# A change to a kernel

A Trainium2 kernel in Tile for eight cores. Each change is traced through the code before it is run; then its result is given, and at the end why.

## The inputs

From the reference program:

~~~python
D_MODEL = 1024
BATCH = 1
SEQ = 512
DEPTH = 2
MEM_LEN = 256
NORM_EPS = 1e-6
RWKV_HEADS = 8
RWKV_HEAD_DIM = 64
RWKV_WIDTH = RWKV_HEADS * RWKV_HEAD_DIM
DECAY_LORA = 64
ICLR_LORA = 64
GATE_LORA = 128
RWKV_IN = 3 * RWKV_WIDTH + 2 * DECAY_LORA + 2 * ICLR_LORA + GATE_LORA
RWKV_SPLITS = [RWKV_WIDTH, 2 * RWKV_WIDTH, 3 * RWKV_WIDTH,
               3 * RWKV_WIDTH + 2 * DECAY_LORA,
               3 * RWKV_WIDTH + 2 * DECAY_LORA + 2 * ICLR_LORA]
SGU_WIDTH = D_MODEL // 2
SGU_GROUPS = 4
SGU_GROUP_DIM = SGU_WIDTH // SGU_GROUPS
SGU_CHUNK = 128
AB_IN = RWKV_IN + 2 * SGU_WIDTH
AB_OUT = RWKV_WIDTH + SGU_WIDTH
DIFF_HEADS = 8
DIFF_HEAD_DIM = 64
DIFF_V_DIM = 2 * DIFF_HEAD_DIM
DIFF_QK_WIDTH = DIFF_HEADS * 2 * DIFF_HEAD_DIM
DIFF_V_WIDTH = DIFF_HEADS * DIFF_V_DIM
DIFF_IN = 2 * DIFF_QK_WIDTH + DIFF_V_WIDTH
Q_BLOCK = 128
CROSS_HEADS = 4
CROSS_HEAD_DIM = D_MODEL // CROSS_HEADS
D_FF = 2816
CONV_WIDTH = 3
N_EVEN = (DEPTH + 1) // 2
N_ODD = DEPTH // 2
~~~

The reference program's inputs, by name, type and shape, before any split over the cores:

~~~text
x: bfloat16 [1, 512, 1024]
mem: bfloat16 [1, 256, 1024]
mem_norm: bfloat16 [1024]
mix_norm: bfloat16 [2, 1024]
cross_norm: bfloat16 [2, 1024]
ffn_norm: bfloat16 [2, 1024]
ab_w_in: bfloat16 [1, 1024, 2944]
ab_shift_prev: bfloat16 [1, 1920]
ab_shift_next: bfloat16 [1, 1920]
rwkv_w0: bfloat16 [1, 2, 512]
rwkv_w2: bfloat16 [1, 2, 64, 512]
rwkv_a0: bfloat16 [1, 2, 512]
rwkv_a2: bfloat16 [1, 2, 64, 512]
rwkv_g2: bfloat16 [1, 128, 512]
rwkv_k_k: bfloat16 [1, 512]
rwkv_k_a: bfloat16 [1, 512]
rwkv_r_k: bfloat16 [1, 8, 64]
rwkv_out_gain: bfloat16 [1, 8, 64]
sgu_v_gain: bfloat16 [1, 512]
sgu_w_s: bfloat16 [1, 4, 128, 128]
sgu_b: bfloat16 [1, 4, 128]
ab_w_out: bfloat16 [1, 1024, 1024]
diff_w_in: bfloat16 [1, 1024, 3072]
diff_q_gain: bfloat16 [1, 64]
diff_k_gain: bfloat16 [1, 64]
diff_lambda_q1: bfloat16 [1, 64]
diff_lambda_k1: bfloat16 [1, 64]
diff_lambda_q2: bfloat16 [1, 64]
diff_lambda_k2: bfloat16 [1, 64]
diff_out_gain: bfloat16 [1, 128]
diff_w_out: bfloat16 [1, 1024, 1024]
cross_wq: bfloat16 [2, 1024, 1024]
cross_wkv: bfloat16 [2, 1024, 2048]
cross_q_gain: bfloat16 [2, 256]
cross_k_gain: bfloat16 [2, 256]
cross_wo: bfloat16 [2, 1024, 1024]
ffn_w_up: bfloat16 [2, 1024, 5632]
ffn_conv_w: bfloat16 [2, 3, 5632]
ffn_conv_b: bfloat16 [2, 5632]
ffn_w_down: bfloat16 [2, 2816, 1024]
~~~

## The kernel

This version passes the check below. Parts that the changes do not touch are left out, as marked.

~~~python
import math
import numpy as np
import concourse.bass as bass
from concourse import mybir
from concourse.kernels.custom_comms import mesh
DBG = None
F32 = mybir.dt.float32
F16 = mybir.dt.float16
I32 = mybir.dt.int32
BF = mybir.dt.bfloat16
ACT = mybir.ActivationFunctionType
OP = mybir.AluOpType
AX = mybir.AxisListType
G8 = [list(range(8))]
EPS = 1e-6
# ... lines 16 to 19 left out
def _consts():
# ... lines 21 to 25 left out
    ist = (i[:, None] == t[None, :]).astype(np.float32)
    comb = (i[:, None] == i[None, :]).astype(np.float32) / 1024.0
# ... lines 28 to 37 left out
    I, T = i[:, None], i[None, :]
# ... lines 39 to 49 left out
def kernel(tc, ins, outs):
# ... lines 51 to 57 left out
    V, S, P, T = nc.vector, nc.scalar, nc.gpsimd, nc.tensor
# ... lines 59 to 61 left out
    def tt(e, out, a, b, op):
        return e.tensor_tensor(out=out, in0=a, in1=b, op=op)
    def stt(out, a, s, b, o0, o1):
        V.scalar_tensor_tensor(out=out, in0=a, scalar=s, in1=b, op0=o0, op1=o1)
    def ts(e, out, a, s1, s2, o0, o1=None):
        if o1 is None:
            e.tensor_scalar(out=out, in0=a, scalar1=s1, scalar2=None, op0=o0)
        else:
            e.tensor_scalar(out=out, in0=a, scalar1=s1, scalar2=s2, op0=o0, op1=o1)
    def act(out, in_, f, **kw):
        return S.activation(out=out, in_=in_, func=f, **kw)
# ... lines 73 to 88 left out
    HS = (slice(0, 64), slice(64, 128))
    h3 = lambda ap: ap.rearrange("p (h c) -> p h c", c=64)
    MW = (128, 128, 96)
    with tc.sbuf_pool(name="cst", bufs=1) as cp, tc.sbuf_pool(name="wts", bufs=6) as wp:
# ... lines 93 to 98 left out
        def rstd_steps(out, ss, scale, eps, q=""):
# ... lines 100 to 121 left out
        xcur = cp.tile([128, 512], F32, name="xcur")
# ... lines 123 to 125 left out
        pp = pp_cm.__enter__()
        def ps(name="ps"):
            return pp.tile([128, 512], F32, name=name, tag="ps")
        def pt2(name="pt"):
            return pp.tile([128, 512], F32, name=name, tag="pt", bufs=2)
        def pf(name="pf"):
            return pp.tile([128, 512], F32, name=name, tag="pf", bufs=3)
        def pfb(name="pf"):
            return pp.tile([128, 1024], BF, name=name, tag="pf", bufs=3)
# ... lines 135 to 138 left out
        id32 = cp.tile([128, 128], F32, name="id32")
# ... lines 140 to 203 left out
        for hf in range(2):
# ... lines 205 to 237 left out
        xres = cp.tile([128, 512], BF, name="xres")
        for hf in range(2):
# ... lines 240 to 247 left out
        ist, comb = c32[:, 0:64], c32[:, 64:192]
        mY, mI, mX = c32[:, 192:256], c32[:, 256:320], c32[:, 320:384]
        cb = lambda j: c32[:, 384 + j:385 + j]
        id16 = c16[:, 0:128]
# ... lines 252 to 268 left out
        xresT = cp.tile([128, 8, 64], BF, name="xresT")
        rs0 = [rp.tile([66, 1], F32, name=f"rs{hf}") for hf in range(2)]
        ssx = [rp.tile([66, 1], F32, name=f"ss{hf}") for hf in range(2)]
        def hprep(hf, steps=()):
# ... lines 273 to 321 left out
        def dz(t_, n, c=512):
            for _ in range(n):
                T.matmul(t_[:, 0:c], wu_[:, 0:128], wu_[:, 0:c], start=True, stop=True, skip_group_check=True)
# ... lines 325 to 360 left out
        def half(zt, hf):
            return lambda i: zt[:, 2 * hf + i, :, :]
# ... lines 363 to 401 left out
        def quad(terms, n=64, dn=0):
            pd = [ps("qA"), ps("qB")]
            dz(pd[0], dn)
            def mm(d, h):
# ... lines 406 to 415 left out
        def ev2(dst, pd, first=S):
# ... lines 417 to 430 left out
        def quadc(lhs, rhs):
            pd = [ps("qA"), ps("qB")]
            def mm(d, h):
# ... lines 434 to 481 left out
        pks = ps("pks")
# ... lines 483 to 490 left out
        S.copy(kS[:], ptk[:])
        tt(P, q2[:], q2[:], kkr[:], OP.mult)
# ... lines 493 to 497 left out
        kb_ = lambda q: kss[:, q * 4:q * 4 + 4].unsqueeze(2).broadcast_to([128, 4, 64])
# ... lines 499 to 504 left out
        tt(P, h3(b_[:]), h3(q2[:]), kss[:].unsqueeze(2).broadcast_to([128, 8, 64]), OP.mult)
        zr_ = zt_()
        pzr0 = zmm(w_r, 2, pf, 0)
        aT = trans("aT", "arc0", at_, (S.copy, S.copy), 5)
        pzr1 = zmm(w_r, 2, pf, 2)
        bT = trans("bT", "s23", bt_, (S.copy, V.tensor_copy))
        kd = big("kd", "s12")
        mA = act(kd[:], tha[:], ACT.Copy, bias=-1.0)
        tt(P, kd[:], kd[:], kaH[:], OP.mult)
        atn = big("atn", "s15b")
        for q in range(2):
            P.tensor_copy(nm(atn)[:, q], pm(at_)[:, q])
        Y, X, Tst = big("Y", "s1"), big("X", "s2"), big("Tst", "s3b")
        Mk, Mrb, Mrk = big("Mk", "s4"), big("Mrb", "s5"), big("Mrk", "s6")
        b4 = lambda m_: m_.unsqueeze(1).broadcast_to([128, 4, 64])
# ... lines 520 to 524 left out
        for g in range(2):
            tt(V, h3(Xh[:, G4[g]]), h3(pxx[g][:, 0:256]), b4(mX), OP.mult)
            mD = tt(V, h3(Y[:, G4[g]]), h3(pyy[g][:, 0:256]), b4(mY), OP.mult)
            S.copy(Yh[:, G4[g]], Y[:, G4[g]])
            Th[g] = rp.tile([128, 256], F16, name="Th", tag="Th", bufs=3)
            tt(P, h3(Tst[:, G4[g]]), h3(Y[:, G4[g]]), b4(ist), OP.add)
            P.tensor_copy(Th[g][:], Tst[:, G4[g]])
# ... lines 532 to 538 left out
        mix_b(mix_a(pzr0, 2, 0), half(zr_, 0))
        mix_b(mix_a(pzr1, 2, 2), half(zr_, 1))
# ... lines 541 to 560 left out
        def transg(name, tag, src):
            o = big(name, tag)
            for g, e in enumerate((S.copy, V.tensor_copy)):
                p_ = pf("ptr")
                for u in range(2):
                    T.transpose(p_[:, u * 128:u * 128 + 128], src[:, (2 * g + u) * 128:(2 * g + u) * 128 + 128], id32[:])
# ... lines 567 to 569 left out
        def quadcg(lhs, rhs):
            pd = [pf("qA"), pf("qB")]
            for h in range(4):
                for d in range(2):
                    for q in range(2):
                        c = h * 128 + d * 64
                        T.matmul(pd[q][HS[d], h * 64:h * 64 + 64], lhs[HS[q], c:c + 64], rhs[HS[q], c:c + 64], start=True, stop=True)
                yield
            return pd
        def masked(dst, pd, m):
            for g in range(2):
                tt(V, h3(dst[:, G4[g]]), h3(pd[g][:, 0:256]), b4(m), OP.mult)
        def ztrg(zt):
            p_ = pf("ptm")
            for i in range(4):
                T.transpose(p_[:, i * 128:i * 128 + 128], zt[:, i, :, :].rearrange("p a t -> p (a t)"), id32[:])
# ... lines 586 to 592 left out
        mix_b(mix_a(pzv0, 2, 8), half(zv_, 0))
        iaD.__exit__(None, None, None)
        kT_ = [None]
        def memtr():
# ... lines 597 to 601 left out
            for q in range(2):
                m32 = rp.tile([128, 4, 128], F32, name="m32", tag=("gt3", "s2")[q])
                tt(V, m32[:], pm_[:, q * 512:q * 512 + 512].rearrange("p (k t) -> p k t", k=4),
                   VB[:, o_mem + q * 4:o_mem + q * 4 + 4].unsqueeze(2).broadcast_to([128, 4, 128]), OP.mult)
                S.copy(mT[0][:, q * 4:q * 4 + 4, :], m32[:])
                tt(P, mT[1][:, q * 4:q * 4 + 4, :], m32[:], mT[0][:, q * 4:q * 4 + 4, :], OP.subtract)
        def pkv():
            p_ = pf("pkv")
            for k in range(8):
                T.matmul(p_[:], mT[0][:, k, :], w_kv[:, k, :], start=(k == 0), stop=False, skip_group_check=True)
                yield
            for k in range(8):
                T.matmul(p_[:, 0:256], mT[1][:, k, :], w_kv[:, k, 0:256], start=False, stop=(k == 7), skip_group_check=True)
                if k % 2:
                    yield
            act(junk[:, 0:256], p_[:, 0:256], ACT.Square, accum_out=kss2[:], scale=mss[:])
# ... lines 618 to 621 left out
        def gen_1():
            pz = yield from zmg(w_v, 2, 2)
            mix_b(mix_a(pz, 2, 10), half(zv_, 1))
# ... lines 625 to 629 left out
            ts(V, cqk[:], cqk[:], 1.0 / 16, None, OP.mult)
            act(junk[:], memt[:], ACT.Square, accum_out=mss[:])
# ... lines 632 to 635 left out
            tt(P, bh_[:], b_[:], eD[:], OP.mult)
            tt(P, kh_[:], kd[:], eD[:], OP.mult)
            yield from memtr()
            p_ = yield from ztrg(zv_)
            S.copy(vS[:], p_[:])
# ... lines 641 to 643 left out
            tt(P, h3(dW[:]), h3(eE[:]), ist.unsqueeze(1).broadcast_to([128, 8, 64]), OP.mult)
            pd = yield from quadcg(kT_[0], aT)
            masked(Mk, pd, mY)
            marks.add("a")
        def gen_1b():
# ... lines 649 to 651 left out
            S.copy(rS[:], p_[:])
            for q in range(2):
                tt(V, pm(rtp)[:, q], nm(rS)[:, q], nm(eP)[:, q], OP.mult)
            tt(P, rt_[:], rS[:], eP[:], OP.mult)
        GC = math.sqrt(2 / math.pi)
        def gelu2(dst, src, n, t1, t2):
            act(t1, src, ACT.Square)
            ts(P, t1, t1, 0.044715, 1.0, OP.mult, OP.add)
# ... lines 660 to 665 left out
        wsT = rp.tile([128, 4, 64], BF, name="wsT")
        vnh = [big(f"vnh{j}", f"vnh{j}", F16) for j in range(2)]
        def gen_2():
# ... lines 669 to 677 left out
            tt(V, us[:].rearrange("p (i t) -> p i t", i=4), pu_[:, 0:256].rearrange("p (i t) -> p i t", i=4),
               rsb[:, 1:65].unsqueeze(1).broadcast_to([128, 4, 64]), OP.mult)
            g1, g2 = gt()
            gelu2(u2[:], us[:], 256, g1[:, 0:256], g2[:, 0:256])
        def gen_sv():
# ... lines 683 to 685 left out
            S.copy(wsT[:], pwt[:, 0:256].rearrange("p (g t) -> p g t", g=4))
            pv_ = pf("psv")
            yield
            for k in range(8):
                for j in range(2):
                    for hf in range(2):
                        T.matmul(pv_[HS[hf], :], hh[j][:, k, 1 + 65 * hf:65 + 65 * hf], w_sv[:, k, :],
# ... lines 693 to 700 left out
            act(gt3[:], v2[:], ACT.Square, accum_out=vss[:])
            rstd(vss[:], vss[:], 0.25 / 512, EPS, "g")
            ts(V, vss[:], vss[:], 0.5, None, OP.mult)
            vn = big("vn", "gt2")
            ts(V, vn[:], v2[:], vss[:], None, OP.mult)
            S.copy(vnh[0][:], vn[:])
            tt(P, vnh[1][:], vn[:], vnh[0][:], OP.subtract)
        def gen_3():
# ... lines 709 to 715 left out
            tt(V, sT[:], pss[:, 0:256].rearrange("p (g t) -> p g t", g=4),
               VB[:, o_sg:o_sg + 4].unsqueeze(2).broadcast_to([128, 4, 64]), OP.mult)
            tt(V, sT[:], sT[:], bB[:], OP.add)
            stt(sT[:], sT[:], 0.5, u2[:].rearrange("p (g t) -> p g t", g=4), OP.mult, OP.mult)
            S.copy(catT[0][:, 4:8, :], sT[:])
# ... lines 721 to 724 left out
        def gen_vc():
            pvc = pfb("pvc")
            for m in range(3):
                T.transpose(pvc[0:MW[m], m * 16:m * 16 + 16], crow[:, m * 128:m * 128 + MW[m]], idb[0:16, 0:16])
            for m in range(3):
                V.tensor_copy(VC[0:MW[m], m, :], pvc[0:MW[m], m * 16:m * 16 + 16])
                for l in range(2):
                    ts(V, VC[0:MW[m], m, l * 8 + 4:l * 8 + 8], VC[0:MW[m], m, l * 8 + 4:l * 8 + 8], 0.5, None, OP.mult)
            tt(V, dqk[:], VB[:, o_dq:o_dq + 1], VB[:, o_dq + 1:o_dq + 2], OP.mult)
            ts(V, dqk[:], dqk[:], 0.125, None, OP.mult)
            ts(V, ogn[:], VB[:, o_do:o_do + 1], 1.0 - LI, None, OP.mult)
            yield
        def gen_4():
            pkt = pf("pkt")
            for dt in range(2):
                T.transpose(pkt[:, dt * 128:dt * 128 + 128], kn[:, dt * 128:dt * 128 + 128], id32[:])
# ... lines 741 to 744 left out
            P.tensor_copy(kvm[:, 0:256], k32[:])
            tt(P, kvm[:, 256:512], k32[:], kvm[:, 0:256], OP.subtract)
        def gen_r():
# ... lines 748 to 751 left out
            pd = yield from quadcg(bT, rT)
            masked(Mrb, pd, mI)
            pd = yield from quadcg(kT_[0], rT)
            masked(Mrk, pd, mI)
# ... lines 756 to 759 left out
        def gen_g():
            sg = rp.tile([128, 64], F32, name="sg")
            act(sg[:], zl[:, 2, :], ACT.Tanh, scale=0.5)
            ts(V, sg[:], sg[:], 0.5, 0.5, OP.mult, OP.add)
# ... lines 764 to 767 left out
            tt(P, rkd[:], rS[:], bcB[:, 2, :], OP.mult)
            tt(P, rkd[:], rkd[:], kd[:], OP.mult)
            bon = rp.tile([128, 8], F32, name="bon")
            V.tensor_reduce(out=bon[:], in_=h3(rkd[:]), axis=AX.X, op=OP.add)
            for _ in range(4):
                yield
            pg = pf("pg")
            for j in range(2):
                for hf in range(2):
                    T.matmul(pg[HS[hf], 0:256], sgh[:, j, :], lw2[:, 2, hf * 256:hf * 256 + 256], start=(j == 0), stop=(j == 1))
            yield
            S.copy(gS[:], pg[:, 0:256])
            tt(P, gg[:], gS[:], bcG[:], OP.mult)
            pbn = pf("pbn")
            for hf in range(2):
                T.matmul(pbn[HS[hf], 0:4], ist, bon[:, hf * 4:hf * 4 + 4], start=True, stop=True)
            yield
            for hf in range(2):
                tt(V, h3(bvg[HS[hf], :]), h3(vS[HS[hf], G4[hf]]), pbn[HS[hf], 0:4].unsqueeze(2).broadcast_to([64, 4, 64]), OP.mult)
            tt(P, bvg[:], bvg[:], gS[:], OP.mult)
# ... lines 788 to 803 left out
        def fill(n):
            for _ in range(n):
# ... lines 806 to 810 left out
        def mmx(pd, lhs, rhs, co, d, l0, r0, st=True):
            def go():
                T.matmul(pd[HS[d], co:co + 64], lhs[HS[d], l0:l0 + 64], rhs[HS[d], r0:r0 + 64], start=st, stop=True, skip_group_check=True)
            return go
        def evxy(pd, n=512):
            o = rp.tile([128, 512], F16, name="XY", tag="XY", bufs=3)
            S.copy(o[:, 0:n], pd[:, 0:n])
# ... lines 818 to 820 left out
        pxy = [ps("xy0"), ps("xy1")]
# ... lines 822 to 833 left out
        for lv in range(1, 6):
            tl, ul = {}, {}
            pn = [None, None]
            for g in range(2):
                if lv < 5:
                    pn[g] = ps("xy")
                for d in range(2):
                    tl[g, d] = [mmx(pT[g], XY[g], Th[g], h * 64, d, h * 64, h * 64, st=(lv == 1 and h == 0)) for h in range(4)]
                    ul[g, d] = []
                    for h in range(4):
                        if lv < 5:
                            ul[g, d].append(mmx(pn[g], XY[g], XY[g], h * 64, d, 256 + h * 64, h * 64))
                        if lv < 4:
                            ul[g, d].append(mmx(pn[g], XY[g], XY[g], 256 + h * 64, d, h * 64, 256 + h * 64))
# ... lines 848 to 852 left out
            for g in range(2):
# ... lines 854 to 863 left out
                XY[g] = evxy(pn[g], 512 if lv < 4 else 256)
                Th[g] = rp.tile([128, 256], F16, name="Th", tag="Th", bufs=3)
# ... lines 866 to 877 left out
        for g in range(2):
            tt(V, gh[:, g * 4:g * 4 + 4, 0:64], h3(pgm[g][:, 0:256]), h3(dW[:, G4[g]]), OP.add)
            S.copy(gh[:, g * 4:g * 4 + 4, 64:128], h3(phm[g][:, 0:256]))
        ghr = rp.tile([128, 8, 128], F32, name="ghr", tag="t4b")
        mesh.tile_mesh_alltoall_device(tc, ghr[:], gh[:], "R p S f -> S p R f", replica_groups=G8)
        st = rp.tile([128, 8, 64], F32, name="st", tag="s16")
        P.memset(st[0:64, 0, :], 0.0)
        P.memset(st[64:128, 7, :], 0.0)
        V.tensor_copy(st[0:64, 1, :], ghr[0:64, 0, 64:128])
        S.copy(st[64:128, 6, :], ghr[64:128, 7, 64:128])
        fill(FG)
        for s in range(1, 7):
            pfw, pbk = ps("pf"), ps("pbk")
            c = 7 - s
            T.matmul(pfw[0:64, 0:64], ghr[0:64, s, 0:64], st[0:64, s, :], start=True, stop=True)
            tt(V, st[0:64, s + 1, :], pfw[0:64, 0:64], ghr[0:64, s, 64:128], OP.add)
            T.matmul(pbk[64:128, 0:64], id32[64:128, 64:128], ghr[64:128, c, 64:128], start=True, stop=False)
            T.matmul(pbk[64:128, 0:64], ghr[64:128, c, 0:64], st[64:128, c, :], start=False, stop=True)
            S.copy(st[64:128, c - 1, :], pbk[64:128, 0:64])
            fill(FS if s < 6 else 0)
        sr = rp.tile([128, 8, 64], F32, name="sr", tag="s17")
        mesh.tile_mesh_alltoall_device(tc, sr[:], st[:], "R p S f -> S p R f", replica_groups=G8)
# ... lines 900 to 908 left out
        py = pt2("py")
        def ymm(lhs, rhs, first, last):
            for j in range(4):
                for hf in range(2):
                    h = hf * 4 + j
                    T.matmul(py[HS[hf], j * 64:j * 64 + 64], lhs[:, h * 64:h * 64 + 64], rhs(h),
                             start=(first and j == 0), stop=last, skip_group_check=True)
        cut = lambda t_: (lambda h: t_[:, h * 64:h * 64 + 64])
        ymm(Mrb, cut(Uv), True, False)
        ymm(Mrk, cut(vS), False, False)
# ... lines 919 to 926 stand in the diff
        act(ysq[:], py[:, 0:256], ACT.Square)
        yg = rp.tile([128, 256], F32, name="yg")
        yss = rp.tile([128, 4], F32, name="yss")
        V.tensor_reduce(out=yss[:], in_=h3(ysq[:]), axis=AX.X, op=OP.add)
        tt(V, yg[:], py[:, 0:256], gg[:], OP.mult)
        rstd(yss[:], yss[:], 1.0 / 64, EPS)
        yo = rp.tile([128, 256], F32, name="yo")
        tt(V, h3(yo[:]), h3(yg[:]), yss[:].unsqueeze(2).broadcast_to([128, 4, 64]), OP.mult)
        tt(V, yo[:], yo[:], bvg[:], OP.add)
        po = [ps("po0"), ps("po1")]
        for h in range(2):
            proj(po[h], catT, w_out, (4, 5, 6, 7), st=True, sp=False, h=h)
        need("end")
        pao = ps("pao")
        dz(pao, 3)
        for j in range(2):
            T.matmul(pao[:, j * 128:j * 128 + 128], yo[:, j * 128:j * 128 + 128], id32, start=True, stop=True)
        pao4 = pao[:, 0:256].rearrange("p (j h t) -> p h j t", j=2, h=2)
        c4 = lambda t_: t_[:, 0:4, :].rearrange("p (h j) t -> p h j t", h=2)
        S.copy(c4(catT[0]), pao4)
        tt(V, c4(catT[1]), pao4, c4(catT[0]), OP.subtract)
        for h in range(2):
# ... lines 949 to 955 stand in the diff
        with tc.sbuf_pool(name="l2", bufs=1) as lp, tc.sbuf_pool(name="wts2", bufs=4) as wp2, tc.psum_pool(name="ps2", bufs=5) as pq_:
            def ps(name="ps"):
                return pq_.tile([128, 512], F32, name=name, tag="ps")
            def pb(name="pb"):
                return pq_.tile([128, 512], F32, name=name, tag="pb", bufs=2)
            wz = cp.tile([128, 512], BF, name="wz")
            P.memset(wz[:], 0.0)
            pdz = pq_.tile([128, 512], F32, name="pdz", tag="dz", bufs=1)
            def dz(n):
                for _ in range(n):
                    T.matmul(pdz[:], wz[:, 0:128], wz[:], start=True, stop=True, skip_group_check=True)
            kva = [lp.tile([128, 8, (768, 512)[l]], F16, name=f"kvall{l}") for l in range(2)]
            mesh.tile_mesh_allgather_device(tc, kva[0][:], kvm[:], "R p f -> S p R f", replica_groups=G8, stream="kv")
            def kv1(w):
                p_ = ps("pkv1")
# ... lines 971 to 973 left out
                jk = lp.tile([128, 512], F32, name="jk", tag="jk")
                km = lp.tile([128, 512], F16, name="km")
                act(jk[:, 0:256], p_[:, 0:256], ACT.Square, accum_out=k_ss[:], scale=mss[:])
# ... lines 977 to 979 left out
                kn1 = lp.tile([128, 256], F32, name="kn1", tag="dsq", bufs=2)
# ... lines 981 to 984 left out
            def kv1b(kn1, km):
                pk_ = ps("pkt1")
                for dt in range(2):
                    T.transpose(pk_[:, dt * 128:dt * 128 + 128], kn1[:, dt * 128:dt * 128 + 128], id32)
                for dt in range(2):
                    act(km[:, dt * 128:dt * 128 + 128], pk_[:, dt * 128:dt * 128 + 128], ACT.Copy, scale=cqk[:, 2 + dt:3 + dt])
                mesh.tile_mesh_allgather_device(tc, kva[1][:], km[:], "R p f -> S p R f", replica_groups=G8, stream="kv")
            def gate(w, g):
                if g is not None:
                    P.tensor_copy(w, g)
            def w1(name, src, pool, g=None):
                w = pool.tile([128, 8, 512], BF, name=name, tag="w")
# ... lines 997 to 1004 stand in the diff
                n, m = ss.shape
                xv, y0, t_ = (lp.tile([128, 64], F32, name=z, tag=z + q, bufs=2)[0:n, 0:m] for z in ("nx", "ny", "nt"))
                L = [lambda: ts(V, xv, ss, scale * 256.0, eps256, OP.mult, OP.add),
                     lambda: ts(V, y0.bitcast(I32), xv.bitcast(I32), -0.5, float(0x5F376908), OP.mult, OP.add)]
                if full:
                    for c, o in ((3.0017818, y0), (12.000005, out)):
                        if m == 1:
                            L.append(lambda: ts(V, t_, y0, xv, y0, OP.mult, OP.mult))
                        else:
                            L.append(lambda: tt(V, t_, y0, y0, OP.mult))
                            L.append(lambda: tt(V, t_, t_, xv, OP.mult))
                        L.append(lambda c=c, o=o: stt(o, t_, c, y0, OP.subtract, OP.mult))
                if not run:
                    return L
                for z, f in enumerate(L):
                    if z in hooks:
# ... lines 1021 to 1062 stand in the diff
                    dz(dn)
                    rs = lp.tile([128, 64], F32, name="nrs", tag="nrs")
                    _, y0 = rs_steps(rs[:], self.pn[:, 0:64], 1.0, EPS * 256.0, "n", not fast)
                    rb = (y0 if fast else rs[:]).unsqueeze(1).broadcast_to([128, 4, 64])
                    hi = [lp.tile([128, 4, 64], F16, name=f"hi{a}", tag=f"hi{a}", bufs=2) for a in range(2)]
                    lo = []
                    for a in range(2):
                        xa = self.xg[:, a * 4:a * 4 + 4, :]
                        if hl:
                            stt(xa, xa, 16.0, rb, OP.mult, OP.mult)
                            S.copy(hi[a][:], xa)
                        elif fast:
                            stt(hi[a][:], xa, 16.0, rb, OP.mult, OP.mult)
                        else:
                            tt(V, hi[a][:], xa, rb, OP.mult)
                    if hl:
                        for a in range(2):
                            lo.append(lp.tile([128, 4, 64], F16, name=f"lo{a}", tag=f"lo{a}"))
                            tt(V, lo[a][:], self.xg[:, a * 4:a * 4 + 4, :], hi[a][:], OP.subtract)
# ... lines 1082 to 1089 stand in the diff
                    ts(V, f[:], f[:], EPS * 256.0, None, OP.mult)
                    return f
            def outproj(oT, wo, ks, goff, dn):
                pp = [ps("pproj0"), ps("pproj1")]
# ... lines 1094 to 1102 stand in the diff
                dz(dn)
                for h in range(2):
                    mms(ks[n // 2:], h)
                for h in range(2):
                    c = slice(h * 256, h * 256 + 256)
                    tt(V, xcur[:, c], xcur[:, c], pp[h][:, 0:256], OP.add)
                N.both()
                return N
            def cross(l, wq, wo, hl, N, goff):
                hi, lo = N.fin(hl, True, 3)
                ef = N.epsf()
                nh = 2 if hl else 1
                pqt = [ps("pqt0"), ps("pqt1")]
                for j, src in enumerate((hi, lo)[0:nh]):
                    for b in range(2):
                        for m in range(4):
                            for k in range(8):
                                T.matmul(pqt[b][:, m * 64:m * 64 + 64], wq[b][:, k, m * 128:m * 128 + 128], src[k // 4][:, k % 4, :],
                                         start=(j == 0 and k == 0 and m == 0), stop=(j == nh - 1 and k == 7), skip_group_check=True)
                qT = [lp.tile([128, 512], F16, name=f"qT{j}", tag=f"qT{j}") for j in range(nh)]
                sq_ = lp.tile([128, 512], F32, name="sq_", tag="hT32")
                for b in range(2):
                    c = slice(b * 256, b * 256 + 256)
                    act(sq_[:, c], pqt[b][:, 0:256], ACT.Square)
                    S.copy(qT[0][:, c], pqt[b][:, 0:256])
                    if hl:
                        tt(V, qT[1][:, c], pqt[b][:, 0:256], qT[0][:, c], OP.subtract)
                pqs = pb("pqs")
                for hf in range(2):
                    for i in range(2):
                        for dt in range(2):
                            c = ((hf * 2 + i) * 2 + dt) * 64
                            T.matmul(pqs[HS[hf], i:i + 1], sq_[:, c:c + 64], ones[:], start=(dt == 0), stop=(dt == 1), skip_group_check=True)
# ... lines 1136 to 1143 left out
                plg = [ps("plg0"), ps("plg1")]
                for i in range(2):
                    n = 0
                    for (qj, kj) in terms:
                        for dt in range(2):
                            for hf in range(2):
                                hd = hf * 2 + i
                                c = (hd * 2 + dt) * 64
                                T.matmul(plg[i][HS[hf], 0:256].rearrange("p (m t) -> p m t", m=2), qT[qj][:, c:c + 64],
# ... lines 1153 to 1157 left out
                for i in range(2):
                    ts(V, mx[:, i:i + 1], mx[:, i:i + 1], qs[:, i:i + 1], None, OP.mult)
                    act(pr_[:, i * 256:i * 256 + 256], plg[i][:, 0:256], ACT.Exp, bias=mx[:, i:i + 1],
                        scale=qs[:, i:i + 1], accum_out=sm[:, i:i + 1])
                dz((7, 9)[l])
                oT = lp.tile([128, 8, 64], F16, name="oT", tag="oT")
                oTi = oT[:].rearrange("p (h i d) t -> p i h d t", h=2, i=2)
                pT_ = lp.tile([128, 512], F16, name="pT", tag="pT")
                ev = (S.copy, V.tensor_copy)
                for i in range(2):
                    V.reciprocal(out=sm[:, i:i + 1], in_=sm[:, i:i + 1])
                    ts(V, dg[:, i, :], id16, sm[:, i:i + 1], None, OP.mult)
                for i in range(2):
                    pat = ps("pat")
# ... lines 1172 to 1175 left out
                for i in range(2):
                    dz(2 - i)
                    po_ = ps("po")
# ... lines 1179 to 1187 left out
                dz(1)
                return outproj(oT, wo, (0, 1, 4, 5, 2, 3, 6, 7), goff, 0)
            def gather(hi, name):
                out = []
                for a in range(2):
                    t_ = lp.tile([128, 8, 256], F16, name=f"ha{a}", tag=f"ha{a}")
                    mesh.tile_mesh_allgather_device(tc, t_[:], hi[a][:].rearrange("p k t -> p (k t)"), "R p f -> S p R f",
                                                    replica_groups=G8, stream=("a", "b")[a])
                    out.append(t_)
                return out
            def ffn(l, wts, N, goff, extra=None):
                wg, wv, wd = wts
                hi, _ = N.fin(dn=0)
                ha = gather(hi, "ha")
                rest = extra(ha[1][0:1, 0, 0:1]) if extra else None
                dz((8, 15)[l])
                hk = lambda k: ha[k // 4][:].rearrange("p r (k t) -> p r k t", k=4)[:, :, k % 4, :]
                at = lp.tile([128, 3, 512], F16, name="at", tag="at")
                def up(pu2, w, m, ks):
                    M = MW[m]
                    for k in ks:
                        T.matmul(pu2[0:M, :].rearrange("p (r t) -> p r t", r=8), w[:, k, m * 128:m * 128 + M], hk(k),
                                 start=(k == 0), stop=(k == 7), skip_group_check=True)
                def center(pu2, m, gv):
                    M = MW[m]
                    c_ = lp.tile([128, 512], F32, name=f"cv{gv}", tag=f"cv{gv}", bufs=2)
                    act(c_[0:M, :], pu2[0:M, :], ACT.Identity, scale=cc(m, gv, 1), bias=cc(m, gv, 3))
                    return c_
                def cc(m, gv, j):
                    q = (l * 2 + gv) * 4
                    return VC[0:MW[m], m, q + j:q + j + 1]
                def taps(c_, pu2, m, gv):
                    M = MW[m]
                    stt(c_[0:M, 1:512], pu2[0:M, 0:511], cc(m, gv, 0), c_[0:M, 1:512], OP.mult, OP.add)
                    stt(c_[0:M, 0:511], pu2[0:M, 1:512], cc(m, gv, 2), c_[0:M, 0:511], OP.mult, OP.add)
                for m in range(2):
                    M = MW[m]
                    pg, pv = ps("pug"), ps("puv")
# ... lines 1226 to 1233 left out
                    th = lp.tile([128, 512], F32, name="th", tag="th", bufs=2)
# ... lines 1235 to 1238 left out
                    if m == 0:
                        tt(P, cv[0:M, :], cv[0:M, :], cg[0:M, :], OP.mult)
                        tt(P, th[0:M, :], th[0:M, :], cv[0:M, :], OP.mult)
                        tt(P, at[0:M, m, :], th[0:M, :], cv[0:M, :], OP.add)
                    else:
                        stt(th[0:M, :], th[0:M, :], 1.0, cg[0:M, :], OP.add, OP.mult)
                        tt(P, at[0:M, m, :], th[0:M, :], cv[0:M, :], OP.mult)
                m, M = 2, MW[2]
                pg = ps("pug")
# ... lines 1248 to 1251 left out
                th = lp.tile([128, 512], F32, name="th", tag="th", bufs=2)
                cv = lp.tile([128, 512], F32, name="cv1", tag="cv1", bufs=2)
                taps(cg, pg, m, 0)
                pvh = [pb("puvh0"), pb("puvh1")]
                for z in range(2):
                    for k in range(8):
                        T.matmul(pvh[z][0:M, 0:256].rearrange("p (r t) -> p r t", r=4), wv[:, k, m * 128:m * 128 + M], hk(k)[:, 4 * z:4 * z + 4, :],
                                 start=(k == 0), stop=(k == 7), skip_group_check=True)
                Z = [slice(0, 256), slice(256, 512)]
                act(th[0:M, :], cg[0:M, :], ACT.Tanh, scale=0.5)
                for z in range(2):
                    act(cv[0:M, Z[z]], pvh[z][0:M, 0:256], ACT.Identity, scale=cc(m, 1, 1), bias=cc(m, 1, 3))
                stt(th[0:M, :], th[0:M, :], 1.0, cg[0:M, :], OP.add, OP.mult)
                for z in range(2):
                    b = z * 256
                    stt(cv[0:M, b + 1:b + 256], pvh[z][0:M, 0:255], cc(m, 1, 0), cv[0:M, b + 1:b + 256], OP.mult, OP.add)
                    stt(cv[0:M, b:b + 255], pvh[z][0:M, 1:256], cc(m, 1, 2), cv[0:M, b:b + 255], OP.mult, OP.add)
                    if z == 0:
                        tt(V, at[0:M, m, 0:192], th[0:M, 0:192], cv[0:M, 0:192], OP.mult)
                    else:
# ... lines 1272 to 1303 stand in the diff
                if l == 0:
                    Nn = Norm(goff)
                for part in range(2):
                    mr = mrs[part]
# ... lines 1308 to 1315 stand in the diff
                    else:
                        xb = lp.tile([128, 256], BF, name="xb", tag=f"xb{part}")
                        tt(V, xb[:], xc, prs[:, 0:256], OP.add)
# ... lines 1319 to 1325 stand in the diff
            def diff(wqkv, wo, dist, slope, nlam, extra, N, goff):
                hi, _ = N.fin(dn=0)
                ha = gather(hi, "ha")
                extra(ha[1][0:1, 0, 0:1])
                dz(14)
                hs = lambda r, k: ha[k // 4][:, r, (k % 4) * 64:(k % 4) * 64 + 64]
                pqk = [ps("pqk0"), ps("pqk1")]
                for b in range(2):
                    for kk in (range(4), range(4, 8)):
                        for ib in range(2):
                            i = b * 2 + ib
                            for k in kk:
                                for u in range(2):
                                    T.matmul(pqk[b][HS[u], ib * 256:ib * 256 + 256], hs(2 * i + u, k), wqkv[:, k, 0:256],
                                             start=(k == 0 and ib == 0), stop=(k == 7), skip_group_check=True)
                pv = ps("pdv")
                for i in range(4):
                    for k in range(8):
                        for u in range(2):
                            T.matmul(pv[HS[u], i * 128:i * 128 + 128], hs(2 * i + u, k), wqkv[:, k, 256:384],
                                     start=(k == 0), stop=(k == 7), skip_group_check=True)
                vt = lp.tile([128, 4, 128], F16, name="dvt", tag="dvt")
# ... lines 1348 to 1352 left out
                sq_ = [lp.tile([128, 512], F32, name="dsq", tag=("jk", "hT32")[b]) for b in range(2)]
                def red(b):
                    V.tensor_reduce(out=ssq[:, b * 8:b * 8 + 8], in_=h3(sq_[b][:]), axis=AX.X, op=OP.add)
                def nrm(b, x):
                    c = x * 128
                    tt(V, g4(qkn[:, 2 * b:2 * b + 2, c:c + 128]), g4(pqk[b][:].rearrange("p (i c) -> p i c", i=2)[:, :, c:c + 128]),
                       r4[:, 2 * b:2 * b + 2, 2 * x:2 * x + 2].unsqueeze(3).broadcast_to([128, 2, 2, 64]), OP.mult)
                kT = lp.tile([128, 512], F16, name="dkT", tag="dkT")
                qT = lp.tile([128, 512], F16, name="dqT", tag="dqT")
                ptb = [pb("ptb0"), pb("ptb1")]
                def trp(b, x):
                    for z in range(2):
                        T.transpose(ptb[b][:, x * 256 + z * 128:x * 256 + z * 128 + 128], qkn[:, 2 * b + z, (1 - x) * 128:(2 - x) * 128], id32)
                for b in range(2):
                    act(sq_[b][:], pqk[b][:], ACT.Square)
# ... lines 1368 to 1373 left out
                S.copy(vt[:], pv[:].rearrange("p (i c) -> p i c", i=4))
                dz(2)
# ... lines 1376 to 1378 left out
                S.copy(qT[:, 0:256], ptb[0][:, 256:512])
                dz(2)
# ... lines 1381 to 1387 left out
                def L(i):
                    pl[i] = [ps("pdl0"), ps("pdl1")]
                    for c in range(2):
                        T.matmul(pl[i][c][:], slope[:], dist[:, 384 - i * 128:896 - i * 128], start=True, stop=False)
                    for c in range(2):
                        T.matmul(pl[i][c][:], qT[HS[c], i * 128:i * 128 + 128], kT[HS[c], :], start=False, stop=True)
                def M(i, c):
                    V.tensor_reduce(out=mx[:, i, c:c + 1], in_=pl[i][c][:], axis=AX.X, op=OP.max, negate=True)
                    pr[i, c] = lp.tile([128, 512], F16, name="dpr", tag="dpr", bufs=4)
                    act(pr[i, c][:], pl[i][c][:], ACT.Exp, bias=mx[:, i, c:c + 1], accum_out=sm[:, i, c:c + 1])
                def D(i, c):
                    s_ = sm[:, i, c:c + 1]
                    V.reciprocal(out=s_, in_=s_)
                    d_ = lp.tile([128, 128], F16, name="ddg", tag="ddg", bufs=4)
                    if c == 0:
                        ts(V, d_[:], id16, s_, None, OP.mult)
                    else:
                        ts(V, d_[:], id16, s_, nlam[:], OP.mult, OP.mult)
                    dg[i, c] = d_
                pats = {}
                def A(i, c):
                    if c == 0:
                        pats[i] = ps("pdat")
                    for m in range(4):
                        T.matmul(pats[i][:, m * 128:m * 128 + 128], pr[i, c][:, m * 128:m * 128 + 128], dg[i, c][:],
                                 start=(c == 0 and m == 0), stop=(c == 1), skip_group_check=True)
                    if c == 1:
                        aTs[i] = lp.tile([128, 512], F16, name="daT", tag="daT", bufs=2)
                        S.copy(aTs[i][:], pats[i][:])
                pO = [pb("pdO0"), pb("pdO1"), None]
                oss = lp.tile([128, 4], F32, name="oss", tag="oss")
                sq_ = lp.tile([128, 512], F32, name="dsq2", tag="hT32")
                def O(i):
                    o_ = pO[(0, 0, 1, 2)[i]]
                    for m in range(4):
                        T.matmul(o_[:, (i == 1) * 128:(i == 1) * 128 + 128], aTs[i][:, m * 128:m * 128 + 128], vt[:, m, :],
                                 start=(m == 0), stop=(m == 3))
                def osq(i):
                    o_ = pO[(0, 0, 1, 2)[i]]
                    act(sq_[:, i * 128:i * 128 + 128], o_[:, (i == 1) * 128:(i == 1) * 128 + 128], ACT.Square, accum_out=oss[:, i:i + 1])
# ... lines 1428 to 1452 left out
                dz(2)
# ... lines 1454 to 1458 left out
                dz(1)
# ... lines 1460 to 1463 left out
                on = lp.tile([128, 4, 128], F32, name="don", tag="jk")
                os_ = lp.tile([128, 8, 64], F16, name="dos", tag="dos")
                osf = os_[:].rearrange("p s t -> p (s t)")
                pO[2] = ps("pdO3")
# ... lines 1468 to 1472 left out
                for b in range(2):
                    n = 2 - b
                    tt(V, on[:, 2 * b:2 * b + n, :], pO[b][:, 0:n * 128].rearrange("p (i c) -> p i c", i=n),
                       oss[:, 2 * b:2 * b + n].unsqueeze(2).broadcast_to([128, n, 128]), OP.mult)
                    if b == 0:
                        B[5]()
                ts(V, on[:, 3, :], pO[2][:, 0:128], oss[:, 3:4], None, OP.mult)
                pot = ps("pdoT")
                pot3 = ps("pdoT3")
                dz(8)
                for i in range(3):
                    T.transpose(pot[:, i * 128:i * 128 + 128], on[:, i, :], id32)
                T.transpose(pot3[:, 0:128], on[:, 3, :], id32)
                act(osf[:, 0:384], pot[:, 0:384], ACT.Copy, scale=ogn[:])
                ts(V, osf[:, 384:512], pot3[:, 0:128], ogn[:], None, OP.mult)
                oT = lp.tile([128, 8, 64], F16, name="oT", tag="oT")
                mesh.tile_mesh_alltoall_device(tc, oT[:], os_[:], "R p S f -> S p R f", replica_groups=G8, stream="a")
                dz(5)
                return outproj(oT, wo, tuple(range(8)), goff, 0)
            def ffn_up_w(l, j, pool, g=None):
                w = pool.tile([128, 8, 512], BF, name=f"wup{j}", tag="w")
# ... lines 1494 to 1497 left out
            def ffn_dn_w(l, pool, g=None):
                wdt = pool.tile([128, 8, 512], BF, name="wd", tag="w")
                wd = wdt[:, 0:6, :].rearrange("p (m a) f -> p m a f", m=3)
# ... lines 1501 to 1506 left out
                return wd
# ... lines 1508 to 1512 left out
            lv = cp.tile([128, 4, 64], BF, name="lv")
# ... lines 1514 to 1519 left out
            wkv1 = wp2.tile([128, 8, 512], BF, name="wkv1", tag="w")
            for j in range(2):
                nc.sync.dma_start(out=wkv1[:, :, j * 256:j * 256 + 256], in_=wkvs[1, :, :, bass.ds(h_own * 256 + j * 1024, 256)])
            def wdiff():
                w = wp.tile([128, 8, 512], BF, name="wqkv", tag="w")
# ... lines 1525 to 1537 left out
            N = Norm((VB, o_cross[0]))
            N.both()
            N = cross(0, wq0, wo0, True, N, (VB, o_ffn[0]))
            dbg("cross0", xcur[:])
            nlam = lp.tile([128, 1], F32, name="nlam", tag="nlam")
            def x0(g):
# ... lines 1544 to 1552 left out
                ts(V, nlam[:], nlam[:], -LI, None, OP.add)
                return rest
            N = ffn(0, f0, N, (VT[0], 8), x0)
            dbg("ffn0", xcur[:])
            N = diff(wqkv, wdo, dist, slope, nlam, load_b, N, (VB, o_cross[1]))
            dbg("mix1", xcur[:])
            N = cross(1, late["wq1"], late["wo1"], False, N, (VB, o_ffn[1]))
            dbg("cross1", xcur[:])
            ffn(1, late["f1"], N, None)
            ms_.__exit__(None, None, None)
~~~

## The check

Each version is built for the chip and then run in the instruction-level simulator with its race detector on. The run must end, and the outputs must be finite and agree with the reference within bounds. A version can fail by a data race, a semaphore race, a deadlock, NaN or inf, wrong values, a read of memory that it has not written, or a refusal by the build. The simulator fills memory that was never written with NaN and refuses most reads of bytes that still belong to an earlier tile. Tile gives a tile its slot at its first write; tiles of one tag take their slots in the order in which the code first writes them, while other ready work may be reordered; a deadlock over slots is found when the kernel is built.

## Change 1, to the kernel above

~~~diff
--- before.py
+++ after.py
@@ -919,8 +919,8 @@
         def proj(p_, lhs, wts, ks=range(8), st=True, sp=True, h=0):
             seq = [(k, j) for j in range(2) for k in ks]
             for i, (k, j) in enumerate(seq):
-                for hf in range(2):
-                    T.matmul(p_[HS[hf], 0:256], lhs[j][:, k, :], wts[hf][:, k, h * 256:h * 256 + 256], start=(st and i == 0),
+                for c in range(4):
+                    T.matmul(p_[:, c * 64:c * 64 + 64], wts[h][:, k, c * 128:c * 128 + 128], lhs[j][:, k, :], start=(st and i == 0 and c == 0),
                              stop=(sp and i == len(seq) - 1), skip_group_check=True)
         ymm(QT, lambda h: sr[:, h, :], False, True)
         ysq = rp.tile([128, 256], F32, name="ysq")
@@ -949,7 +949,7 @@
             proj(po[h], catT, w_out, (0, 1, 2, 3), st=False, sp=True, h=h)
         for h in range(2):
             c = slice(h * 256, h * 256 + 256)
-            tt(V, xcur[:, c], po[h][:, 0:256], xres[:, c], OP.add)
+            tt(V, xcur[:, c], po[h][:, 0:256], xresT[:, 4 * h:4 * h + 4, :].rearrange("p k t -> p (k t)"), OP.add)
         dbg("mix0", xcur[:])
         pp_cm.__exit__(None, None, None)
         rw_cm.__exit__(None, None, None)
@@ -997,8 +997,6 @@
                 gate(w[0:1, 0, 0:1], g)
                 nc.sync.dma_start(out=w[:], in_=src)
                 return w
-            on128 = lp.tile([128, 128], F32, name="on128")
-            P.memset(on128[:], 1.0 / 1024)
             ones = lp.tile([128, 1], F32, name="ones")
             P.memset(ones[:], 1.0)
             def rs_steps(out, ss, scale, eps256, q, full=True, hooks={}, run=True):
@@ -1021,42 +1019,27 @@
                         hooks[z]()
                     f()
                 return xv, y0
+            onb = lp.tile([128, 128], BF, name="onb")
+            P.memset(onb[:], 1.0 / 1024)
+            x3 = xcur[:].rearrange("p (k t) -> p k t", k=8)
             class Norm:
                 def __init__(self, goff):
-                    self.jk = lp.tile([128, 512], F32, name="jk", tag="jk")
-                    self.ss = lp.tile([128, 2], F32, name="nss", tag="nss", bufs=2)
-                    self.rd = lp.tile([128, 2, 64], F32, name="nrd", tag="nrd")
+                    self.sb = lp.tile([128, 8, 64], BF, name="nsb", tag="nsb", bufs=2)
                     self.xg = lp.tile([128, 8, 64], F32, name="nxg", tag="nxg")
                     self.goff = goff
                     self.pn = None
-                def sq(self, h):
-                    c = slice(h * 256, h * 256 + 256)
-                    act(self.jk[:, c], xcur[:, c], ACT.Square, accum_out=self.ss[:, h:h + 1])
-                def nrd(self, h):
-                    ts(V, self.rd[:, h, :], ist, self.ss[:, h:h + 1], None, OP.mult)
-                def tr(self, h):
-                    self.pt = ps("pnt")
-                    for j in range(2):
-                        T.transpose(self.pt[:, j * 128:j * 128 + 128], xcur[:, (2 * h + j) * 128:(2 * h + j) * 128 + 128], id32)
+                def half(self, h):
+                    c = slice(h * 4, h * 4 + 4)
+                    act(self.sb[:, c, :], x3[:, c, :], ACT.Square)
                     vt, o = self.goff
-                    gb = vt[:, o:o + 8].rearrange("p (a j) -> p a j", a=2)[:, :, 2 * h:2 * h + 2].unsqueeze(3).broadcast_to([128, 2, 2, 64])
-                    tt(V, self.xg[:].rearrange("p (a j) t -> p a j t", a=2)[:, :, 2 * h:2 * h + 2, :],
-                       self.pt[:, 0:256].rearrange("p (j a t) -> p a j t", j=2, a=2), gb, OP.mult)
-                def half(self, h):
-                    self.sq(h)
-                    self.nrd(h)
-                    self.tr(h)
+                    tt(V, self.xg[:, c, :], x3[:, c, :], vt[:, o + h * 4:o + h * 4 + 4].unsqueeze(2).broadcast_to([128, 4, 64]), OP.mult)
                 def both(self):
-                    self.sq(0)
-                    self.sq(1)
-                    self.nrd(0)
-                    self.tr(0)
-                    self.nrd(1)
-                    self.tr(1)
+                    self.half(0)
+                    self.half(1)
                 def mm(self):
                     self.pn = pb("pn")
-                    for h in range(2):
-                        T.matmul(self.pn[:, 0:64], on128[:], self.rd[:, h, :], start=(h == 0), stop=(h == 1))
+                    for k in range(8):
+                        T.matmul(self.pn[:, 0:64], onb[:], self.sb[:, k, :], start=(k == 0), stop=(k == 7))
                 def fin(self, hl=False, fast=False, dn=0):
                     dz(1)
                     self.mm()
@@ -1082,8 +1065,9 @@
                     return hi, lo
                 def epsf(self):
                     pc = pb("pnc")
-                    for h in range(2):
-                        T.matmul(pc[:, 0:1], comb, self.ss[:, h:h + 1], start=(h == 0), stop=(h == 1))
+                    for k in range(8):
+                        for hf in range(2):
+                            T.matmul(pc[HS[hf], 0:1], self.sb[:, k, :], onb[:, 0:1], start=(k == 0), stop=(k == 7), skip_group_check=True)
                     f = lp.tile([128, 1], F32, name="epsf", tag="epsf")
                     xv, y0 = rs_steps(None, pc[:, 0:1], 1.0, EPS * 256.0, "e", False)
                     ts(V, f[:], y0, xv, y0, OP.mult, OP.mult)
@@ -1094,9 +1078,9 @@
                 n = len(ks)
                 def mms(kk, h):
                     for k in kk:
-                        for hf in range(2):
-                            T.matmul(pp[h][HS[hf], 0:256], oT[:, k, :], wo[hf][:, k, h * 256:h * 256 + 256],
-                                     start=(k == ks[0]), stop=(k == ks[-1]))
+                        for c in range(4):
+                            T.matmul(pp[h][:, c * 64:c * 64 + 64], wo[h][:, k, c * 128:c * 128 + 128], oT[:, k, :],
+                                     start=(k == ks[0] and c == 0), stop=(k == ks[-1]), skip_group_check=True)
                 N = Norm(goff)
                 for h in range(2):
                     mms(ks[0:n // 2], h)
@@ -1272,32 +1256,36 @@
                         stt(cv[0:M, 255:256], pvh[1][0:M, 0:1], cc(m, 1, 2), cv[0:M, 255:256], OP.mult, OP.add)
                         stt(cv[0:M, 256:257], pvh[0][0:M, 255:256], cc(m, 1, 0), cv[0:M, 256:257], OP.mult, OP.add)
                         tt(V, at[0:M, m, 192:512], th[0:M, 192:512], cv[0:M, 192:512], OP.mult)
-                def down(pd_, part, s2, mm):
-                    for u in range(2):
-                        s = s2 * 2 + u
-                        for m in mm:
-                            for hf in range(2):
-                                T.matmul(pd_[HS[hf], u * 256:u * 256 + 256], at[0:MW[m], m, s * 64:s * 64 + 64],
-                                         wd[0:MW[m], m, hf, part * 256:part * 256 + 256], start=(m == 0 and u == 0), stop=(m == 2),
-                                         skip_group_check=True)
-                def evac(ms, pd_, s2):
-                    (V.tensor_copy if s2 % 2 else S.copy)(ms[:, s2 * 2:s2 * 2 + 2, :], pd_[:].rearrange("p (u f) -> p u f", u=2))
+                def down(pd_, j, mm):
+                    for m in mm:
+                        T.matmul(pd_[:], wd[0:MW[m], m, j // 4, (j % 4) * 128:(j % 4) * 128 + 128], at[0:MW[m], m, :],
+                                 start=(m == 0), stop=(m == 2))
+                def evac(ms, pd_, j):
+                    q = j % 4
+                    o = q if l == 0 else (q % 2) * 2 + q // 2
+                    (V.tensor_copy if q % 2 else S.copy)(ms[:, :, o * 64:o * 64 + 64], pd_[:].rearrange("p (s t) -> p s t", s=8))
+                if l == 1:
+                    pxn = pb("pxn")
+                    xnat = lp.tile([128, 512], F32, name="xnat", tag="hT32")
+                    for q in range(4):
+                        k0 = (q // 2) * 4 + q % 2
+                        T.matmul(pxn[:, q * 128:q * 128 + 128], x3[:, k0:k0 + 3:2, :], id32, start=True, stop=True)
+                    S.copy(xnat[:], pxn[:])
                 mrs = []
+                pds = {}
+                for j in range(5):
+                    pds[j] = ps("pd")
+                    down(pds[j], j, (0, 1))
+                dz(5)
                 for part in range(2):
                     ms = lp.tile([128, 8, 256], F16, name="ms", tag=f"ms{part}")
-                    if part == 0:
-                        pds = [ps("pd") for _ in range(4)]
-                        for s2 in range(4):
-                            down(pds[s2], 0, s2, (0, 1))
-                        dz(5)
-                        for s2 in range(4):
-                            down(pds[s2], 0, s2, (2,))
-                            evac(ms, pds[s2], s2)
-                    else:
-                        for s2 in range(4):
-                            pd_ = ps("pd")
-                            down(pd_, 1, s2, (0, 1, 2))
-                            evac(ms, pd_, s2)
+                    for j in range(part * 4, part * 4 + 4):
+                        if j < 5:
+                            down(pds[j], j, (2,))
+                        else:
+                            pds[j] = ps("pd")
+                            down(pds[j], j, (0, 1, 2))
+                        evac(ms, pds[j], j)
                     mr = lp.tile([128, 8, 256], F16, name="mr", tag=f"mr{part}")
                     mesh.tile_mesh_alltoall_device(tc, mr[:], ms[:], "R p S f -> S p R f", replica_groups=G8, stream=("a", "b")[part])
                     mrs.append(mr)
@@ -1308,8 +1296,13 @@
                     dz((1, 0)[part])
                     prs = pb("prs")
                     for r in range(8):
-                        T.matmul(prs[:, 0:256], id16, mr[:, r, :], start=(r == 0), stop=(r == 7))
-                    xc = xcur[:, part * 256:part * 256 + 256]
+                        if l == 0:
+                            T.matmul(prs[:, 0:256], id16, mr[:, r, :], start=(r == 0), stop=(r == 7))
+                        else:
+                            for q in range(2):
+                                T.matmul(prs[:, q * 128:q * 128 + 128], mr[:, r, q * 128:q * 128 + 128], id16,
+                                         start=(r == 0 and q == 0), stop=(r == 7), skip_group_check=True)
+                    xc = (xnat if l else xcur)[:, part * 256:part * 256 + 256]
                     if l == 0:
                         tt(V, xc, xc, prs[:, 0:256], OP.add)
                         Nn.half(part)
@@ -1319,7 +1312,7 @@
                         xa = lp.tile([128, 8, 256], BF, name="xa", tag=f"ms{part}")
                         mesh.tile_mesh_allgather_device(tc, xa[:], xb[:], "R p f -> S p R f", replica_groups=G8, stream=("a", "b")[part])
                         for hf in range(2):
-                            c = hf * 512 + part * 256
+                            c = part * 512 + hf * 256
                             nc.sync.dma_start(out=outs[0][0][:, c:c + 256].rearrange("(r t) f -> t r f", r=8),
                                               in_=xa[HS[hf], :, :])
                 return Nn if l == 0 else None
~~~

### Trace

1. Hunks in order.
 - `proj`: output becomes transposed, `p_[:, c*64:c*64+64]`, stationary `wts[h][:, k, c*128:...]`, moving `lhs[j][:, k, :]`; `start` once per bank.
 - Residual add reads `xresT` (declared `[128, 8, 64]` BF) instead of `xres`.
 - `on128` goes; `onb` (BF, 1/1024) and the view `x3` of `xcur` come.
 - `Norm`: `jk`, `nss`, `nrd` uses go; `nsb` BF, bufs=2; `half`, `both`, `mm` rewritten.
 - `epsf`: 16 small matmuls into `pc[HS[hf], 0:1]`.
 - `outproj`: transposed like `proj`.
 - `down`/`evac`: eight output chunks j; five `pd` tiles open; `pxn` (tag pb), `xnat` (tag hT32).
 - Reduction at l == 1 uses `mr` slices as stationary against `id16`; output columns become `part*512 + hf*256`.

2. Layout of the new `xcur`. Before, partition = hf*64 + t and column f meant feature hf*512 + f, as the old output `c = hf * 512 + part * 256` shows. After, `x3[p, k, t]` holds feature k*128 + p, if `wts[h]` holds output features h*512 to h*512+511. The old `wts[hf][:, k, h*256:...]` written to partitions HS[hf] says exactly that. The new chunk (h, c) is feature h*512 + c*128 + p, so k = 4h + c, and `po[h]` column c*64 + t goes to xcur column h*256 + c*64 + t = k*64 + t. This closes by index.

3. `proj` operands: stationary [128 x 128] BF, moving `lhs[j][:, k, :]` = [128, 64] (catT `[.., 4:8, :]` receives `sT`, [128,4,64]). Output is 128 partitions by 64 columns. In the old call `lhs` was the stationary [128, 64], output 64 partitions; K = 128 is unchanged. `wts` and `lhs` were already paired in one matmul, so the dtypes stay paired.

4. `proj` flags. First call `ks=(4,5,6,7), st=True, sp=False`: start at i=0, c=0 only. That clears the bits of the bank over all four quadrants, as M = 128. Chunks c=1..3 at i=0 find clear bits and overwrite; later ones accumulate. This is the first idiom of the PSUM page of the Trainium skill. The second call has `st=False`, so no start. Is `po[h]` alone in its bank? A [128,512] F32 tile is 2 KiB. Stop is on the last i for every c. Closed.

5. Residual. Is `xresT` [p, k, t] = x[t, k*128+p], and written? It is declared before `hprep`, whose body lies within lines 273 to 321, left out. Its only printed line is the declaration. Its k order is not printed. `xresT[:, 4h:4h+4, :]` is [128, 4, 64], rearranged with k and t adjacent and contiguous, to [128, 256], matching `po[h][:, 0:256]`. What the left-out lines put in there decides whether it is the plain input transposed, without norm weight. The diff does not add a writer. The name says residual transposed; an orphan declaration would have been an odd thing in the passing version, so a writer exists in left-out lines or it does not; the printed lines do not settle it.

6. Is `xresT` alive at the residual? It comes from `cp` (bufs=1, no shared tag shown), which stays open over everything. One PSUM input (`po`) and one SBUF input: legal. BF residual as `xres` was BF as well; `xres` is still declared and perhaps still loaded, harmless.

7. Norm. `half(h)`: Square of `x3[:, 4h:4h+4, :]` into BF `sb`; xg = x * gain with `vt[:, o+4h : o+4h+4]`. Before, `gb` viewed `vt[:, o:o+8]` as (a j), a the half, j the chunk in it: column o + a*4 + j is gain of feature a*512 + j*128 + p, thus k = a*4 + j. The transpose wrote `xg[.. a, j ..]` with the same order. The new columns o + k agree. `fin` reads `xg[:, a*4:a*4+4, :]`, unchanged, feeding hi[a][p, k%4, t]. Consistent.

8. `mm`: sum over k and partitions of sb/1024, output [128, 64], all rows equal to the mean square of t. Old: on128 (1/1024) times rd with ist diagonal, two halves: the same quantity. onb value 1/1024 is exact in BF. sb in BF gives relative rounding 2^-9 per term, random over 1024 terms; the mean square error is about 2^-9/sqrt(1024), negligible. Both operands BF, legal. `onb` is written by the Pool memset before `Norm` in program order.

9. `nsb` bufs=2: does any older tile still have readers when a third is first written? Norms occur in sequence: cross0, ffn0, diff, cross1, ffn1. `N = Norm(goff)` in outproj is created while the old N has been finished by `fin` and `epsf`. Tiles take slots at `half`. `epsf` runs right after `fin`, before outproj. `xg` bufs=1: its next writer follows the earlier `fin` read, as before. In ffn, `Nn = Norm(goff)` writes after `N.fin`. No cycle. Old tag `jk` in Norm: other users (`kv1`, `dsq`, `don`) keep it, so the tag stays; `hT32` also.

10. `epsf`: old `comb` @ ss gave mean square per (hf, t) partition, the same in both halves. New: lhsT = `sb[:, k, :]` [128, 64], rhs `onb[:, 0:1]`, out at partitions HS[hf], column 0. Groups hf=0 and hf=1 are in different quadrant pairs; start for hf=0 clears quadrants 0-1, hf=1 clears 2-3, independent. `f` is used per partition with `pqs`, laid out `[HS[hf], i]` with t within: both want t on partition hf*64 + t. Agrees. `pc` uses tag pb with 2 bufs, as before; `pn` is the other.

11. `onb[:, 0:1]` moving is one BF column; `ones` at `pqs` uses one column too. Two-byte aligned start is element-aligned. A [128,1] fp32 PSUM result is legal. One moving column with BF imposes nothing that the Trainium skill forbids.

12. outproj: `wo[h][:, k, c*128:...]` where the old one used `wo[hf][:, k, h*256:...]` over the 512 columns of each: same re-indexing as step 2. oT F16 paired with wo BF as before: mixed 16-bit. start at k == ks[0] and c == 0; mms for h=0 with ks[0:n//2], h=1 likewise, then lines `dz(dn)`, then the rest. `dz` writes pdz, a separate tile. For k = ks[0], c=0 clears the bank; c=1..3 overwrite; k later accumulates. For cross ks = (0,1,4,5,2,3,6,7): start at k=0, stop at k=7 last. pp tiles are `ps`, bank-private. `tt(V, xcur[:, c], xcur[:, c], pp[h][:, 0:256])` now meets transposed xcur: consistent.

13. `Norm.half` writes ordering in `both`: after both xcur adds; dependence tracked. `N = Norm(goff)` before allocs only.

14. PSUM space: tag ps 5, pb 2, dz 1 = 8 banks; unchanged. Removed `pnt` from ps.

15. Down: `pd_[:]` [128, 512] = wd chunk [M, 128] stationary by `at[0:M, m, :]` [M, 512] moving; 512 columns fit a bank. wd index: `wd[.., m, hf, f]` with hf = j//4 and (j%4)*128: feature j*128 + p. `wd` is the rearranged `(m a) f` view, the int indices leave [M, 128], unit step. Column s*64 + t of `at`: rank s tokens, as the old `s * 64` slice shows. Right. start on m=0 over the full bank.

16. Slots: five `pd` in ps (bufs=5), with (0, 1) matmuls first. The earlier ps tiles `pug`, `puv` must be released; their readers (`taps`, `center`, earlier code) need no pd. Each of the five pds is first written at m=0, in order. m=2 of `pug` at m, M = 2: pg is a ps tile read by `taps`, before. `at[.., 2, :]` is written from pvh (pb) and cg; needs no ps slot. No cycle. j=5 needs slot of pd[0], released by evac(0), which precedes. The `pxn` in pb: pvh0, pvh1 hold both pb slots; pxn waits for the readers of one of them, which do not depend on pxn. But PE order: pxn matmuls stand before `down(.., (0,1))` in PE program order, and the pvh readers are V/S work, not later PE work. No cycle, only a stall. Then `prs` part 0 and 1 take pb after pxn is evacuated.

17. `pxn` matmul: lhsT `x3[:, k0:k0+3:2, :]` takes k0 and k0+2: [128, 2, 64] as stationary, 128 columns with two free dims. Does a slice to k0+3 stay in range? q=0: k0=0, 0:3:2 → 0, 2. q=1: k0=1 → 1, 3. q=2: k0=4 → 4, 6. q=3: k0=5, 5:8:2 → 5, 7. In range. Output partition = a*64 + t, columns q*128 + p: partition half a=0 holds chunk k0, half 1 holds k0+2. rhs id32 is F32 [128, 128]; at this point `id32` is used unsliced elsewhere as an operand (`yo..., id32`). Column step: stationary free pattern [[128,2],[1,64]] in F32. An F32 stationary is loaded by the matmul; multi-dimension stationary is a start and step/count pairs, as the SBUF page of the Trainium skill describes operands. `xcur` F32 with `id32` F32 match. In the passing code `kn` etc. are single-dim, but `zt[:, i, :, :].rearrange("p a t -> p (a t)")` merged its dims. The verdict on 2-D stationary: output [128, 128] from free size 128. Legal by the operand form. Each of four start=True writes clears the bank bits, but each group is one matmul, so nothing is accumulated over.

18. Output layout, l == 1. `xnat` column q*128 + p: q=0 → k 0 (half 0), 2 (half 1); q=1 → k 1, 3; q=2 → 4, 6; q=3 → 5, 7. Part 0 covers q=0,1: partition half hf, column f of 256: feature (hf*2 + f//128)*128 + f%128 = hf*256 + f. Part 1 adds 512. Output `c = part*512 + hf*256`. Agrees.

19. evac l=1: j=q (mod 4), o = (q%2)*2 + q//2: q=0→0, 1→2, 2→1, 3→3. So ms[p, s, o*64+t]: chunk order 0, 2, 1, 3. mr slice q'=0, columns 0:128 holds chunks 0 (64 tokens) and 2; transposed by matmul with id16: output partitions 0-63 = t of chunk 0, 64-127 = t of chunk 2, columns p. Matches xnat q=0. q'=1 holds chunks 1, 3. Matches. l=0: o=q, so ms column q*64+t; sum with id16 gives chunk part*4+q at prs column q*64+t, added to xcur columns part*256 + ...: matches x3. `Nn.half(part)` touches chunks 4 part..4 part+3 only, which are complete.

20. `ms[:, :, o*64:o*64+64]` [128, 8, 64] and pd view [128, 8, 64]: match. The alltoall slices S on dim 1, "R p S f -> S p R f", unchanged. `prs` l=1: start at r=0, q=0 clears, q=1 overwrites, then accumulates. mr F16 with id16: previously paired.

21. `xnat` tag hT32 bufs=1: earlier holders `sq_` in cross and diff have the shape [128,512] F32 and their readers are done before ffn(1). Later holders: none. Written before `xc` reads. xcur is read by pxn after cross1's outproj adds. For l=1 xcur is not updated: `xb = xc + prs` only. Good.

22. `xa` tag `ms{part}` allgather destination: BF [128,8,256], slot reused after ms read, unchanged. xb is [128, 256] with partitions (hf, t); output DMA matches.

23. Are any other readers of the old xcur layout or removed names left? `self.ss`, `self.rd`, `on128`, `comb`: no printed user remains; lines 1062 to 1082 use `self.pn` and `self.xg`. `dbg` prints xcur only with DBG, which is None. `ist` still used elsewhere. `Norm((VB, o_cross[0]))` and `(VT[0], 8)` keep their k-ordered gains. The shared weights wq0 etc. contract over hi, unaffected.

24. `x3` by `xcur[:].rearrange` is a view; class methods see it by closure. `half` inside the class named `half` shadows nothing in method scope: `self.half` is used.

25. SBUF: removed on128 512 B, nss, nrd 512 B; added onb 256 B, nsb 2×1024 B. Net about +1.3 KB; small, and jk is kept by others.

26. Weighing. Every index mapping closes. What stays open is `xresT` (step 5), whose writer is unprinted; its presence in the passing code in [p, k, t] form next to `hprep` suggests it holds x transposed, and the change relies on it. The riskiest new access is `x3[:, k0:k0+3:2, :]` as stationary, closed by the range check in step 17. The forecast is a pass.

Verdict before the run: it passes the check (chance of passing: 75 in 100).

### Result

The version was refused by the build.

~~~text
AssertionError: matmul: the stationary operand (lhsT) lowers to [[512, 128], [128, 2], [1, 64]], which must be a [K, M] pattern with exactly one free dimension (got 3 dims including the partition dim); slice or rearrange lhsT so its free dims merge (the compiler back end: "RHS AP can only have one free dimension")
~~~

## Trying a fix

The build refuses a matmul without `perf_mode=DoubleRow` whose stationary operand has two free dimensions that do not merge into one. The numbers belong to `x3[:, k0:k0+3:2, :]` in the `pxn` loop: 512 fp32 per partition row of `xcur`, two chunks 2 * 64 = 128 elements apart, then 64 tokens. Chunks k0 and k0+2 are not adjacent, so the pattern cannot merge to 128 columns. Step 17 accepted this form. A repair has to give each matmul one chunk as stationary and still put chunk k0 on partitions 0-63 and k0+2 on 64-127. Two matmuls, written to `HS[0]` and `HS[1]`, do so without a copy and keep the order that the reduction and output expect. The other printed stationary operands of the change, `wts[h]`, `wo[h]`, `self.sb[:, k, :]`, `wd` and `mr`, are single runs of 64, 96 or 128 columns.

~~~diff
--- before.py
+++ after.py
@@ -1270,5 +1270,6 @@
                     for q in range(4):
                         k0 = (q // 2) * 4 + q % 2
-                        T.matmul(pxn[:, q * 128:q * 128 + 128], x3[:, k0:k0 + 3:2, :], id32, start=True, stop=True)
+                        for a in range(2):
+                            T.matmul(pxn[HS[a], q * 128:q * 128 + 128], x3[:, k0 + 2 * a, :], id32, start=True, stop=True)
                     S.copy(xnat[:], pxn[:])
                 mrs = []
~~~

Each stationary is now [128, 64] with one free dimension, and the identity of 128 columns gives 64 partitions by 128 columns. Eight single-matmul groups tile `pxn` fully; starts clear bits only in their own quadrants and nothing accumulates, so no sum is lost. Tile and bank counts do not change. The remaining risks were hidden by the refusal: the unprinted writer and chunk order of `xresT`, and the five open `pd` tiles. Both look likely to hold. Chance of passing: 82 in 100.

The patched version passed the check.

The pass confirms that one chunk per matmul cures the fault, and that the likely but unprinted writer of `xresT` held; the patched version was not run on a chip. Nothing of the change is given up, at eight matmuls for four. Three statements need correcting. In "64, 96 or 128 columns", 96 is `wd`'s contraction rows at m=2. The list in that sentence leaves out `onb[:]` in `mm`, one run of 128 columns. In "has to give each matmul one chunk", a contiguous copy of each pair would also serve.

## Why change 1 failed

The rule comes from the message, here for a matmul without `perf_mode=DoubleRow`: the pattern of its stationary operand must merge into one free dimension. Two chunks of several columns each with a gap between them never do; single columns at one constant step are already one dimension. Before the change, the printed transposes of `xcur` took `(2 * h + j) * 128` to 128 columns further on, one unbroken run, and `zt` was merged by its `rearrange`.

On a chip. The build refuses this version, so no program exists and nothing reaches a chip.

The trace in hindsight. Step 17 is wrong. It wrote out the stationary as "[[128,2],[1,64]]" and then closed it with "Legal by the operand form", resting on the start and step/count pairs of the SBUF page of the Trainium skill. That page describes what an operand can encode, not what the matmul's stationary accepts. The passing code pointed the other way: `zt[:, i, :, :].rearrange("p a t -> p (a t)")` merges the free dimensions before the transpose, and step 17 noticed this yet drew nothing from it. Patterns with more free dimensions, such as `hk(k)`, appear among the printed matmuls as moving operands or outputs, not as stationaries.

Step 26 named this access as the riskiest but closed it with "the range check", which bears on bounds, not on the number of dimensions. The index order that steps 17 to 19 worked out for `pxn`, `ms` and the output holds: the patched version keeps it and passes.

To carry over. When a change passes a strided multi-chunk slice as the stationary operand of a matmul, compute its steps and confirm that the free dimensions merge into one; a range check does not show this.
